# A change to a kernel

A Trainium2 kernel in raw Bass. Each change is traced through the code before it is run; then its result is given, and at the end why.

## The inputs

From the reference program:

~~~python
D_MODEL = 1024
BATCH = 1
SEQ = 1024
DEPTH = 1
DEC_BATCH = 8
DEC_SEQ = 1
PAST_LEN = 2048
PAGE_SIZE = 128
MLA_HEADS = 8
MLA_Q_RANK = 256
MLA_KV_RANK = 128
MLA_NOPE_DIM = 64
MLA_ROPE_DIM = 32
MLA_V_DIM = 64
MLA_LATENT = MLA_KV_RANK + MLA_ROPE_DIM
DIL_PATTERNS = ((128, 1), (512, 4), (2048, 16))
DIL_GROUP_HEADS = 4
DIL_HEADS = DIL_GROUP_HEADS * len(DIL_PATTERNS)
DIL_HEAD_DIM = 64
D_FF = 2816
ROPE_THETA = 10000.0
RMS_EPS = 1e-6
Q_BLOCK = 128
N_BRANCHES = 2
IN_SPLITS = (MLA_Q_RANK, MLA_KV_RANK, MLA_ROPE_DIM,
             DIL_HEADS * DIL_HEAD_DIM, DIL_HEADS * DIL_HEAD_DIM, DIL_HEADS * DIL_HEAD_DIM,
             N_BRANCHES * D_MODEL)
IN_COLS = sum(IN_SPLITS)
kernel_name = "mla_dilated_gated_macaron_step"
~~~

The reference program's inputs, by name, type and shape:

~~~text
x_prompt: float32 [1, 1024, 1024]
x_sample: float32 [8, 1, 1024]
cache_mla: float32 [1, 160, 128, 160]
cache_win0: float32 [1, 8, 128, 2, 4, 64]
cache_win1: float32 [1, 8, 512, 2, 4, 64]
cache_win2: float32 [1, 8, 2048, 2, 4, 64]
page_table: int32 [8, 16]
norm_ffn1: float32 [1, 1024]
ffn1_w_gate: float32 [1, 1024, 2816]
ffn1_w_up: float32 [1, 1024, 2816]
ffn1_w_down: float32 [1, 2816, 1024]
norm_mix: float32 [1, 1024]
w_in: float32 [1, 1024, 4768]
b_gate: float32 [1, 2048]
mla_q_norm: float32 [1, 256]
mla_kv_norm: float32 [1, 128]
mla_w_uq: float32 [1, 256, 768]
mla_w_uk: float32 [1, 128, 8, 64]
mla_w_uv: float32 [1, 128, 8, 64]
w_o_mla: float32 [1, 512, 1024]
w_o_dil: float32 [1, 256, 1024]
w_out: float32 [1, 1024, 1024]
norm_ffn2: float32 [1, 1024]
ffn2_w_gate: float32 [1, 1024, 2816]
ffn2_w_up: float32 [1, 1024, 2816]
ffn2_w_down: float32 [1, 2816, 1024]
norm_final: float32 [1024]
~~~

## The kernel

This version passes the check below. Parts that the changes do not touch are left out, as marked.

~~~python
from contextlib import ExitStack
import numpy as np
import concourse.bass as bass
from concourse import mybir
F32 = mybir.dt.float32
F32R = mybir.dt.float32r
BF16 = mybir.dt.bfloat16
U16 = mybir.dt.uint16
I32 = mybir.dt.int32
ALU = mybir.AluOpType
ACT = mybir.ActivationFunctionType
AX = mybir.AxisListType.X
P = 128
# ... lines 14 to 16 left out
NS = 8
# ... lines 18 to 27 left out
NG = 3
GH = 4
HD = 64
# ... lines 31 to 35 left out
MSCALE = float(96 ** -0.5)
DSCALE = float(HD ** -0.5)
# ... lines 38 to 42 left out
U_MIX = U_GATE + 16
U_OUT = U_MIX + KD
U_FFN2 = U_OUT + KD
N_UNIT = U_FFN2 + U_FFN
RING = 4
RAW = 2
UW = 1024
PW = 768
G_NORM = [0, 8, 16, 24]
G_Q, G_KV, G_BIAS = 32, 34, 35
N_GAIN = 51
N_DDS = NS + 2
N_DDX = N_DDS + 5
# ... lines 56 to 61 stand in the diff
    def by(self, instruction):
        instruction.then_inc(self.sem, 1)
        self.k += 1
        return self.base + self.k
    def loop(self, i, per):
        self.before = self.base + self.k
        self.base, self.k, self.per = i * per + self.before, 0, per
    def end(self, n):
        assert self.k == self.per, (self.k, self.per)
        self.base, self.k = self.before + n * self.per, 0
def build(nc, io):
    with ExitStack() as ctx:
        def sem(name):
            return ctx.enter_context(nc.semaphore(name))
# ... lines 76 to 89 left out
        st_max = sb("st_max", [P, 8])
# ... lines 91 to 101 left out
        def at(offset, name, shape, dt=F32):
            n = 4
            for s in shape[1:]:
                n *= s
            assert offset % 32 == 0 and offset + n <= ARENA, (name, offset, n)
            return nc.alloc_sbuf_tensor_at(name, shape, dt, offset=base + offset)
# ... lines 108 to 159 left out
        qabs = at(80640, "qabs", [P, NS, MH])
        q_rope = at(80896, "q_rope", [32, NS, MH])
        s_tmp = at(81152, "s_tmp", [NS * MH, NS])
        s_stat = at(81184, "s_stat", [NS * MH, 8])
        s_new = at(81216, "s_new", [NS * MH, NS])
        s_newT = at(81248, "s_newT", [NS, NS * MH])
        ckv_nat = at(81504, "ckv_nat", [NS, P])
        olat = at(82016, "olat", [P, NS, MH])
        dprobs = at(24576, "dprobs", [NS * MH, PAST])
        dprobsT = at(32768, "dprobsT", [P, NPG, NS * MH])
        olatT = at(36864, "olatT", [MH, NS * P])
# ... lines 171 to 189 stand in the diff
        comb = at(26112, "comb", [P, 2, 8, 256])
        od_hi = at(66048, "od_hi", [P, 2, TOK], F32R)
        od_lo = at(74304, "od_lo", [P, 2, TOK], F32R)
        m_hi = at(0, "m_hi", [P, KD, TOK], F32R)
        m_lo = at(33024, "m_lo", [P, KD, TOK], F32R)
        sgt = at(115616, "sgt", [P, 2, 2, TW])
        gated = at(121248, "gated", [P, TW])
        ps = ctx.enter_context(nc.psum_tensor("ps", [P, 8, 512], F32))
        x_landed = [sem(f"x_landed{t}") for t in range(NT)]
        norm_const_landed = sem("norm_const_landed")
        const_landed = sem("const_landed")
# ... lines 201 to 285 left out
        dd_pe = sem("dd_pe")
        dd_v = sem("dd_v")
        dd_act = sem("dd_act")
        dd_pool = sem("dd_pool")
        g_landed = [sem(f"g_landed{s}") for s in range(2)]
        gs_ready = sem("gs_ready")
        gmax_done = sem("gmax_done")
        gneg_done = sem("gneg_done")
        gp_done = sem("gp_done")
        gT_ready = sem("gT_ready")
        gT_even = sem("gT_even")
# ... lines 297 to 303 stand in the diff
        oa_ready = sem("oa_ready")
        od_hi_done = sem("od_hi_done")
        od_done = sem("od_done")
        sg_landed = [sem(f"sg_landed{s}") for s in range(2)]
        y_ready = sem("y_ready")
        g_mulA = sem("g_mulA")
        g_mulB = sem("g_mulB")
        merged = sem("merged")
        m_hi_done = sem("m_hi_done")
        m_ready = sem("m_ready")
        out_ready = sem("out_ready")
# ... lines 315 to 343 left out
        def group_tile(g, n):
            s, per = STRIDE[g], SEQ // P // STRIDE[g]
            first = n // per + (n % per) * P * s
            return slice(first, first + (P - 1) * s + 1, s)
# ... lines 348 to 354 left out
            return 3 * (c - 4) + t + 1
        N_VST = [sum(2 if j % 9 == 8 else 1 for j in range(s, 9 * NG, 2)) for s in range(2)]
        def n_rope_add(e):
            return 4 * (e // 3) + e % 3 + 1 + (e % 3 == 2)
        STEPS = [(h, i) for h in range(2) for i in range(8)]
        PT_GROUPS = []
        for s, (h, i) in enumerate(STEPS):
            for a in range(0, i + 1, 4):
                PT_GROUPS.append((s, a, min(4, i + 1 - a)))
        GROUP_OF = [[n for n, gr in enumerate(PT_GROUPS) if gr[0] == s] for s in range(16)]
        assert len(PT_GROUPS) == 24
        GSTEPS = [(g, n) for g in range(NG) for n in range(8)]
        def by_sequence(z):
            return z.rearrange("p (b x) -> p b x", x=136)[:, :, 0:MH].rearrange("p b h -> p h b")
        DD_N, DD_T, DD_X, DD_P, DD_LAST = 8, 9, 11, 13, 15
        DD_S = [ps[0:32, 6, 256:384], ps[0:32, 6, 384:512], ps[0:32, 7, 256:384]]
        win_in = [io["cache_win0"], io["cache_win1"], io["cache_win2"]]
        win_out = [io["win0_out"], io["win1_out"], io["win2_out"]]
        block = ctx.enter_context(nc.Block())
        @block.sync
        def _(sp):
            def load_unit(n, s):
                sp.dma_start(raw[:, s], io["wstream"][bass.ds(n, 1)].rearrange("a p c -> p (a c)")
                             ).then_inc(w_landed[s], 16)
            def shift_window(g, first, n):
                src = win_in[g][:, bass.ds(first + 1, n)].rearrange("b w k h e -> b w (k h e)")
                dst = win_out[g][:, bass.ds(first, n)].rearrange("b w k h e -> b w (k h e)")
                sp.dma_start(dst, src).then_inc(win_copied, 16)
            def load_x(t):
                sp.dma_start(x[:, :, tile(t)], io["xT"].rearrange("m p t -> p m t")[:, :, tile(t)]
                             ).then_inc(x_landed[t], 16)
            load_x(0)
            sp.dma_start(ones[:], io["ones"]).then_inc(norm_const_landed, 16)
            sp.dma_start(gains[:], io["gains"]).then_inc(norm_const_landed, 16)
# ... lines 389 to 392 left out
            for dst, src in ((ident, "ident"), (identb.bitcast(U16), "identb"), (masks.bitcast(U16), "masks"),
                             (rope_m, "rope_m"), (rope_c, "rope_c"), (rope_s, "rope_s"), (seq_mask, "seq_mask"),
                             (pages, "pages")):
                sp.dma_start(dst[:], io[src]).then_inc(const_landed, 16)
# ... lines 397 to 403 left out
            for n in range(4 * N2 + RAW, U_MIX):
                sp.wait_ge(split_done, n - RAW + 1)
                load_unit(n, n % RAW)
                if n == 4 * N2 + RAW + 1:
                    sp.wait_ge(down_evac, 2 + 24 * NPAIR)
                    sp.dma_start(io["x_mid"], x[:].rearrange("p m t -> p (m t)")).then_inc(x_kept, 16)
            sp.wait_ge(proj_ready, 96)
            sp.dma_start(pw_raw[:], io["pairw"][0]).then_inc(pw_landed, 16)
# ... lines 412 to 415 left out
            for p in range(4):
                with sp.Fori(0, 2 * NPG) as j:
                    page = sp.value_load(pages[0:1, bass.ds(j + 2 * NPG * p, 1)], min_val=0,
                                         max_val=io["cache_mla"].shape[1] - 1)
                    sp.dma_start(latn[:, bass.ds(j + 2 * NPG * p, 1), :],
                                 io["cache_mla"][0, bass.ds(page, 1)].rearrange("a p c -> p a c")
                                 ).then_inc(latn_landed[p], 16)
                if p < 3:
                    sp.wait_ge(pw_split, p + 1)
                    sp.dma_start(pw_raw[:], io["pairw"][p + 1]).then_inc(pw_landed, 16)
            sp.wait_ge(om_done, 9)
            sp.dma_start(wukT[:], io["wukT"]).then_inc(dec_landed, 16)
            sp.dma_start(wuv[:], io["wuv"]).then_inc(dec_landed, 16)
            def load_group(g):
                sp.dma_start(q_g[g % 2][:], io["q_T"][g].rearrange("c p t -> p c t")).then_inc(g_landed[g % 2], 16)
                sp.dma_start(k_g[g % 2][:], io["k_T"][g].rearrange("c p t -> p c t")).then_inc(g_landed[g % 2], 16)
                sp.dma_start(v_g[g % 2][:], io["v_sub"][g].rearrange("(n p) c -> p n c", p=P)
# ... lines 433 to 437 left out
            load_group(0)
            sp.wait_ge(snat_stored, 16 * 10)
            sp.wait_ge(latn_read, NS)
            for b in range(NS):
                sp.dma_start(q_b[:, b], io["q_nat"][b:b + 1].to_broadcast([P, NG * 256])).then_inc(kvd_landed[b], 16)
                for g, (w, d) in enumerate(GROUPS):
                    sp.dma_start(kv_d[:, g, b], win_in[g][b].rearrange("(i d) k h e -> d i (k h e)", d=d)[0]
                                 ).then_inc(kvd_landed[b], 16)
                if b == 1:
                    sp.wait_ge(om_done, 11)
                    for k, name in enumerate(("q_rows", "k_rows", "v_rows")):
# ... lines 449 to 467 stand in the diff
            sp.wait_ge(od_done, 5)
            for m in range(KD):
                for t in range(NT):
                    j = NT * m + t
                    if j >= 2:
                        sp.wait_ge(g_mulB, j - 1)
                    sp.dma_start(sgt[:, j % 2, :, 0:TILES[t][1]],
                                 io["gates"].rearrange("(a m) p t -> m p a t", a=2)[m][:, :, tile(t)]
                                 ).then_inc(sg_landed[j % 2], 16)
                if m == 1:
                    sp.wait_ge(od_done, 5)
                    sp.dma_start(x[:].rearrange("p m t -> p (m t)"), io["x_mid"]).then_inc(x_back, 16)
# ... lines 480 to 482 left out
            first = U_MIX + RAW + KD
            with sp.Fori(0, N1) as i:
                for k in range(4):
                    sp.wait_ge(split_done, 4 * i + (first + k - RAW + 1))
                    load_unit(4 * i + (first + k), (first + k) % RAW)
                shift_window(1, i * ROWS1, ROWS1)
            shift_window(0, 0, GROUPS[0][0] - 1)
            first += 4 * N1
            n_loop = (N_UNIT - first) // 4
            with sp.Fori(0, n_loop) as i:
                for k in range(4):
                    sp.wait_ge(split_done, 4 * i + (first + k - RAW + 1))
                    load_unit(4 * i + (first + k), (first + k) % RAW)
            for n in range(first + 4 * n_loop, N_UNIT):
                sp.wait_ge(split_done, n - RAW + 1)
                load_unit(n, n % RAW)
            for t in range(NT):
                sp.wait_ge(xn_done, 3 * 24 + KD * (t + 1))
                sp.dma_start(io["yT"].rearrange("m p t -> p m t")[:, :, tile(t)], x[:, :, tile(t)]
# ... lines 502 to 506 left out
        def _(pool):
# ... lines 508 to 527 left out
            def split_units(first, end):
                with pool.Fori(first // RING, end // RING) as i:
                    for k in range(RING):
                        split_unit(RING * i + k, k, 32 * i + 16 * (k // RAW + 1), RING * i + k - RING + 1)
            def split_straight(first, end):
                for n in range(first, end):
# ... lines 534 to 568 left out
            for b in range(NS):
                pool.wait_ge(kvd_landed[b], 64)
                if b >= 2:
                    pool.wait_ge(dd_v, b - 1)
                nc.gpsimd.tensor_tensor(qk_d[:, b % 2], kv_d[:, :, b, 0:256],
                                        q_b[:, b].rearrange("p (g c) -> p g c", g=NG), ALU.mult).then_inc(dd_pool, 1)
# ... lines 575 to 580 left out
        def _(pe):
            mm = nc.tensor.matmul
            def mm3(out, wh, wl, xh, xl, start, stop):
                a = mm(out, wh, xh, start=start, stop=False)
                mm(out, wh, xl, start=False, stop=False)
                return a, mm(out, wl, xh, start=False, stop=stop)
            def norm(q, t):
# ... lines 588 to 590 left out
                mm(ps[:, t, 0:TILES[t][1]], ones[:], acc[:, tile(t)], start=True, stop=True).then_inc(ss_ready, 1)
# ... lines 592 to 631 left out
            def ffn(w, n0, released):
# ... lines 633 to 635 left out
                with pe.Fori(0, (NPAIR - 1) // 2) as i:
                    for half in range(2):
                        s = 2 * half
                        n = 12 * i + (n0 + 4 + 6 * half)
                        gate_up(4 * i + (f0 + 2 + 2 * half), 0, n, s, 2)
                        gate_up(4 * i + (f0 + 3 + 2 * half), 1, n + 2, (s + 2) % 4, 2)
                        down(2 * i + (p0 + half), half, n + 4, s)
# ... lines 643 to 674 left out
            for g in range(NG):
# ... lines 676 to 678 left out
                for i in range(9):
# ... lines 680 to 682 left out
                    cols = group_tile(g, i) if i < 8 else slice(TOK - P, TOK)
                    out = ps[:, 6 + j % 2, 0:256]
                    for k in range(KD):
# ... lines 686 to 688 left out
                        a = mm(out, u_hi[:, k, cols], wh, start=k == 0, stop=False)
                        mm(out, u_lo[:, k, cols], wh, start=False, stop=False)
                        b = mm(out, u_hi[:, k, cols], wl, start=False, stop=k == KD - 1)
# ... lines 692 to 694 left out
                if g == 1:
                    pe.wait_ge(small_sq, 3)
                    pe.wait_ge(dve_read, n_dve_read(15, 2))
                    for t in range(NT):
                        mm(ps[:, t, 0:TILES[t][1]], ones[:], stage[:, 0, tile(t)], start=True, stop=False)
                        mm(ps[:, t, 0:TILES[t][1]], ones[:], stage[:, 1, tile(t)], start=False, stop=True
                           ).then_inc(small_ss, 1)
                    for t in range(NT):
                        mm(ps[:, 3 + t, 0:TILES[t][1]], ones[:], stage[:, 2, tile(t)], start=True, stop=True
# ... lines 704 to 723 left out
            with pe.Fori(0, 4) as i:
# ... lines 725 to 738 left out
                for c in range(2):
                    half = slice(512 * c, 512 * c + 512)
                    _, last = mm3(ps[:, 6 + c, :], pw_hi[:, 512:640], pw_lo[:, 512:640],
                                  ckv_hi[:, half], ckv_lo[:, half], True, True)
# ... lines 743 to 745 left out
                for n in range(8):
                    out = ps[:, n // 4, (n % 4) * P:(n % 4 + 1) * P]
                    cols = slice(n * P, n * P + P)
                    mm(out, ckv_hi[:, cols], pw_hi[:, 640:768], start=True, stop=False)
                    mm(out, ckv_lo[:, cols], pw_hi[:, 640:768], start=False, stop=False)
                    last = mm(out, ckv_hi[:, cols], pw_lo[:, 640:768], start=False, stop=True)
# ... lines 752 to 755 left out
                def scores(s):
# ... lines 757 to 759 left out
                    for a in range(0, n + 1, 4):
# ... lines 761 to 763 left out
                        last = mm(ps[:, bank, 0:w], qT[h][0:96, n * P:(n + 1) * P],
                                  kT[h][0:96, a * P:a * P + w], start=True, stop=not diag)
                        if diag:
                            last = mm(ps[:, bank, w - P:w], identb[:], masks[:, P:2 * P], start=False, stop=True)
# ... lines 768 to 777 left out
                def values(s):
# ... lines 779 to 783 left out
                    for k in range(n + 1):
                        last = mm(ps[:, 6 + s % 2, 0:HD], probsT[:, s % 2, k * P:(k + 1) * P],
                                  v_pair[:, k, h * HD:(h + 1) * HD], start=k == 0, stop=k == n)
# ... lines 787 to 822 left out
            for h in range(MH):
                last = mm(ps[:, 0, h * NS:(h + 1) * NS], wukT[:, h * P:(h + 1) * P], qs_all[0:64, h],
# ... lines 825 to 828 left out
            for u in range(4 * NS):
# ... lines 830 to 835 left out
                mm(out, z_hi[:, z], lt_hi[:, u % 4], start=b == 0, stop=False)
                mm(out, z_lo[:, z], lt_hi[:, u % 4], start=False, stop=False)
                mm(out, z_hi[:, z], lt_lo[:, u % 4], start=False, stop=False)
                mm(out, z_rope[:, z], krm[:, u % 4], start=False, stop=b == NS - 1).then_inc(lat_read, 1)
            mm(ps[0:64, 4, 0:NS], qabs[:].rearrange("p b h -> p (b h)"), ckv_s[:], start=True, stop=False)
            dm.by(mm(ps[0:64, 4, 0:NS], q_rope[:].rearrange("p b h -> p (b h)"), kr_s[:], start=False, stop=True))
# ... lines 842 to 850 left out
            for b in range(NS):
                out = ps[0:MH, b // 4, (b % 4) * P:(b % 4 + 1) * P]
                heads = slice(b * MH, (b + 1) * MH)
                mm(out, s_newT[:, heads], ckv_nat[:], start=True, stop=False)
                for j in range(NPG):
                    last = mm(out, dprobsT[:, j, heads], latn[:, b * NPG + j, 0:P], start=False, stop=j == NPG - 1)
# ... lines 857 to 862 left out
            for h in range(MH):
                last = mm(ps[(h % 2) * 64:(h % 2) * 64 + 64, 3 + h % 2, (h // 2) * NS:(h // 2 + 1) * NS],
                          wuv[:, h * 64:(h + 1) * 64], olat[:, :, h], start=True, stop=True)
            dm.by(last)
            dd = Tally(dd_pe)
            def dsampled(s):
                if s == DD_T:
                    pe.wait_ge(dd_v, N_DDS)
                    for g in range(NG):
                        last = nc.tensor.transpose(DD_S[g], s_d[:, g], ident[:])
                    dd.by(last)
                if s == DD_P:
                    pe.wait_ge(dd_v, N_DDP)
                    for g in range(NG):
                        last = nc.tensor.transpose(ps[:, 6, 256 + g * 32:256 + (g + 1) * 32], p_d[:, g],
                                                   ident[0:32, 0:32])
# ... lines 879 to 895 stand in the diff
                    pe.wait_ge(g_landed[g % 2], 48 * (g // 2 + 1))
                if s >= 2:
                    pe.wait_ge(gp_done, s - 1)
                two = prev_tile(g, n)
                w = 2 * P if two else P
                k0 = (n - 1 if two else n) * P
                mask = masks[:, 0:2 * P] if two else masks[:, 2 * P:3 * P] if g == 2 else masks[:, P:2 * P]
                for j in range(GH):
                    h = SLOT_HEAD[j]
                    rows = slice(64 * (h % 2), 64 * (h % 2) + 64)
                    out = ps[:, 2 * (s % 2) + j // 2, 256 * (j % 2):256 * (j % 2) + w]
                    mm(out, q_g[g % 2][rows, h // 2, n * P:(n + 1) * P], k_g[g % 2][rows, h // 2, k0:k0 + w],
                       start=True, stop=False)
                    last = mm(out, identb[:], mask, start=False, stop=True)
                last.then_inc(gs_ready, 1)
            def gtransposes(s):
# ... lines 912 to 914 left out
                for half in range(2):
                    if s >= 1:
                        pe.wait_ge(gT_odd if half else gT_even, s)
                    for j in range(2 * half, 2 * half + 2):
                        for k in range(2 if two else 1):
                            c = 256 * (j % 2) + k * P
                            last = nc.tensor.transpose(ps[:, 4 + half, c:c + P],
                                                       gprobs[:, s % 2, 256 * j + k * P:256 * j + k * P + P], ident[:])
                    last.then_inc(gT_ready, 1)
            def gvalues(s):
                g, n = GSTEPS[s]
                two = prev_tile(g, n)
                pe.wait_ge(gT_even, s + 1)
                pe.wait_ge(gT_odd, s + 1)
                if s >= 2:
                    pe.wait_ge(go_kept, s - 1)
                for j in range(GH):
                    h = SLOT_HEAD[j]
                    for k in range(2 if two else 1):
                        kt = n - 1 + k if two else n
                        last = mm(ps[:, 6 + s % 2, j * HD:(j + 1) * HD],
                                  gprobsT[:, s % 2, 256 * j + k * P:256 * j + k * P + P],
                                  v_g[g % 2][:, kt, h * HD:(h + 1) * HD], start=k == 0, stop=k == (1 if two else 0))
                last.then_inc(go_ready, 1)
            pe.wait_ge(om_done, 11)
            gscores(0)
            for s in range(24):
                dsampled(s)
                if s < 23:
                    gscores(s + 1)
                if s > 0:
                    gvalues(s - 1)
                gtransposes(s)
            gvalues(23)
            pe.wait_ge(cb_v, N_CBV)
            for c in range(2):
                for n in range(8):
                    last = nc.tensor.transpose(ps[:, 2 * c + n // 4, (n % 4) * P:(n % 4 + 1) * P],
                                               comb[:, 0, n, c * P:(c + 1) * P], ident[:])
                    if n % 4 == 3:
                        last.then_inc(oa_ready, 1)
            pe.wait_ge(od_done, 5)
            for m in range(KD):
                n = U_MIX + m
# ... lines 959 to 998 left out
        def _(act):
# ... lines 1000 to 1007 left out
            def root(q, t):
# ... lines 1009 to 1011 left out
                A(rstd[:, tile(t)], ps[:, t, 0:TILES[t][1]], ACT.Sqrt, bias=eps[:], scale=1.0 / D
# ... lines 1013 to 1065 left out
            def ffn(w):
# ... lines 1067 to 1069 left out
                with act.Fori(0, (NPAIR - 1) // 2) as i:
                    for half in range(2):
                        for c in range(2):
                            hidden(4 * i + (f0 + 2 + 2 * half + c), c, 1 - half, 2 * i + (p0 + 1 + half))
# ... lines 1074 to 1076 left out
            def store_roped(c):
                g, w = divmod(c - 4, 4)
                act.wait_ge(rope_add, 4 * (c - 4) + 4)
                dst = io["q_T"] if w < 2 else io["k_T"]
# ... lines 1081 to 1107 left out
            def store_v(j):
                g, i = divmod(j, 9)
                act.wait_ge(v_evac, j + 1)
                if i < 8:
                    act.dma_start(io["v_sub"][g, i * P:(i + 1) * P], v_stage[:, j % 2]).then_inc(v_stored[j % 2], 16)
                else:
                    src = v_stage[120:128, j % 2]
                    act.dma_start(io["v_rows"].rearrange("(b h) (g e) -> b g h e", h=GH, g=NG)[:, g],
                                  src.rearrange("b (h e) -> b h e", h=GH)).then_inc(v_stored[j % 2], 16)
# ... lines 1117 to 1126 left out
            for k in range(2):
                for t in range(NT):
                    act.wait_ge(small_ss, 3 * k + t + 1 if k == 0 else 6)
                    dst = rq[:, tile(t)] if k == 0 else stage[:, 0, tile(t)]
                    A(dst, ps[:, 3 * k + t, 0:TILES[t][1]], ACT.Sqrt, bias=eps[:], scale=1.0 / (256 if k == 0 else P)
# ... lines 1132 to 1135 left out
            act.dma_start(io["ckv_T"], ckv[:]).then_inc(lat_stored, 16)
            act.dma_start(io["kr_T"], kr[64:96, :]).then_inc(lat_stored, 16)
            act.wait_ge(snat_evac, 3)
            nat = samp_nat[:].rearrange("b (g w) p -> b g (w p)", g=NG)
            act.dma_start(io["q_nat"].rearrange("b (g c) -> b g c", g=NG), nat[:, :, 0:256]).then_inc(snat_stored, 16)
            for g in range(NG):
                act.dma_start(win_out[g][:, GROUPS[g][0] - 1, 0].rearrange("b h e -> b (h e)"), nat[:, g, 256:512]
                              ).then_inc(snat_stored, 16)
                for name, c in (("q_rows", 0), ("k_rows", 256)):
                    act.dma_start(io[name].rearrange("(b h) (g e) -> b g h e", h=GH, g=NG)[:, g],
                                  nat[:, g, c:c + 256].rearrange("b (h e) -> b h e", h=GH)).then_inc(snat_stored, 16)
            P0 = 3 * N_CHUNK
            A0 = n_act_read(15, 2)
            with act.Fori(0, 4) as i:
                for k in range(4):
# ... lines 1151 to 1155 left out
                    for t in range(NT):
                        w = TILES[t][1]
                        act.wait_ge(proj_ready, 12 * i + (P0 + 3 * k + t + 1))
                        A(stage[:, slot, tile(t)], ps[:, 3 * (k % 2) + t, 0:w], ACT.Sigmoid,
                          bias=bias_col[:, k % 2:k % 2 + 1]).then_inc(act_read, 1)
                    act.wait_ge(act_read, 12 * i + (A0 + 3 * k + 3))
                    act.dma_start(io["gates"][bass.ds(4 * i + k, 1)].rearrange("a p t -> p (a t)"),
# ... lines 1163 to 1179 left out
            with act.Fori(0, 4) as i:
# ... lines 1181 to 1195 left out
                for s in range(16):
# ... lines 1197 to 1199 left out
                    A(probs[:, s % 2, 0:w], ps[:, 2 * (s % 2):2 * (s % 2) + 2, :].rearrange("p a c -> p (a c)")[:, 0:w],
                      ACT.Exp, bias=st_negm[:, s % 8:s % 8 + 1], scale=MSCALE,
                      accum_out=st_den[:, s % 8:s % 8 + 1]).then_inc(probs_done, 1)
# ... lines 1203 to 1218 left out
            da.by(A(dprobs[:], ps[0:64, 0:4, :].rearrange("p a c -> p (a c)"), ACT.Exp,
                    bias=s_stat[:, 3:4], scale=MSCALE, accum_out=s_stat[:, 4:5]))
            da.by(A(s_stat[:, 5:6], s_stat[:, 0:1], ACT.Exp, bias=s_stat[:, 3:4], scale=MSCALE))
# ... lines 1222 to 1228 left out
            def dsampled(s):
                if s == DD_X:
                    act.wait_ge(dd_v, N_DDX)
                    for g in range(NG):
                        dda.by(A(p_d[:, g], DD_S[g], ACT.Exp, bias=n_d[:, 5:6], scale=DSCALE,
                                 accum_out=n_d[:, 6 + g:7 + g]))
                    dda.by(A(n_d[:, 10:13], n_d[:, 0:3], ACT.Exp, bias=n_d[:, 5:6], scale=DSCALE,
                             accum_out=n_d[:, 9:10]))
            def gcopy_odd(s):
                two = prev_tile(*GSTEPS[s])
                act.wait_ge(gT_ready, 2 * s + 2)
                w = 256 if two else P
                A(gprobsT[:, s % 2, 512:1024].rearrange("p (j c) -> p j c", j=2)[:, :, 0:w],
                  ps[:, 5, :].rearrange("p (j c) -> p j c", j=2)[:, :, 0:w], ACT.Copy).then_inc(gT_odd, 1)
            act.wait_ge(om_done, 11)
            for s in range(24):
                dsampled(s)
                two = prev_tile(*GSTEPS[s])
                w = 256 if two else P
                act.wait_ge(gneg_done, s + 1)
# ... lines 1249 to 1256 stand in the diff
            gcopy_odd(23)
            act.wait_ge(cb_v, 3)
            A(wgt[:], wgt[:], ACT.Exp).then_inc(cb_act, 1)
            for c in range(4):
                act.wait_ge(oa_ready, c + 1)
                A(od_hi[:, c // 2, (c % 2) * 512:(c % 2) * 512 + 512], ps[:, c, :], ACT.Copy).then_inc(od_hi_done, 1)
            A(od_hi[:, :, SEQ:TOK], osd[:], ACT.Copy).then_inc(od_hi_done, 1)
            for j in range(NT * KD):
                m, t = divmod(j, NT)
                act.wait_ge(merged, j + 1)
                A(m_hi[:, m, tile(t)], m32[:, j % 3, 0:TILES[t][1]], ACT.Copy).then_inc(m_hi_done, 1)
# ... lines 1268 to 1271 left out
        def _(dve):
# ... lines 1273 to 1276 left out
            def normalize(q, t, m):
# ... lines 1278 to 1285 left out
                V.scalar_tensor_tensor(dst, x[:, m, tile(t)], gains[:, G_NORM[q] + m:G_NORM[q] + m + 1],
                                       rstd[:, tile(t)], ALU.mult, ALU.mult).then_inc(xn_done, 1)
# ... lines 1288 to 1314 left out
            def hidden(f, c, par):
                for t in range(NT):
# ... lines 1317 to 1322 left out
                    V.tensor_tensor(h32[:, b, 0:w], ps[:, 3 + t, 0:w], silu[:, b, 0:w], ALU.mult).then_inc(h_mul, 1)
# ... lines 1324 to 1326 left out
            def add_down_block(p, j, m, t):
                dve.wait_ge(down_ready, 24 * p + (j + 2))
                V.scalar_tensor_tensor(x[:, m, tile(t)], ps[:, 6 + j % 2, 0:TILES[t][1]], 0.5, x[:, m, tile(t)],
                                       ALU.mult, ALU.add).then_inc(down_evac, 1)
# ... lines 1331 to 1333 left out
            def ffn(w):
# ... lines 1335 to 1337 left out
                with dve.Fori(0, (NPAIR - 1) // 2) as i:
                    for half in range(2):
                        for c in range(2):
                            hidden(4 * i + (f0 + 2 + 2 * half + c), c, 1 - half)
                        add_down(2 * i + (p0 + half))
# ... lines 1343 to 1347 left out
            for c in range(3, N_CHUNK):
                for t in range(NT):
# ... lines 1350 to 1352 left out
                    if c == 3:
# ... lines 1354 to 1356 left out
                        kt.by(V.tensor_tensor(rot[r, t % 2, 0:w], ps[0:32, bank, 0:w], rope_m[0:32, tile(t)], ALU.mult))
                        n = kt.by(V.tensor_tensor(swapped[r, t % 2, 0:w], ps[32:64, bank, 0:w], rope_m[32:64, tile(t)],
                                                  ALU.mult))
# ... lines 1360 to 1368 left out
                    V.tensor_tensor(rot[:, e % 2, 0:w], ps[:, bank, 0:w], rope_c[:, tile(t)], ALU.mult
                                    ).then_inc(dve_read, 1)
                    V.tensor_tensor(swapped[:, e % 2, 0:w], swapped[:, e % 2, 0:w], rope_s[:, tile(t)], ALU.mult
# ... lines 1372 to 1394 left out
            for k in range(2):
                r = rq[:] if k == 0 else stage[:, 0]
                for t in range(NT):
# ... lines 1398 to 1400 left out
                    for c in range(2 if k == 0 else 1):
                        z = cq[:, c, tile(t)] if k == 0 else ckv[:, tile(t)]
                        col = (G_Q if k == 0 else G_KV) + c
                        st.by(V.scalar_tensor_tensor(z, z, gains[:, col:col + 1], r[:, tile(t)], ALU.mult, ALU.mult))
# ... lines 1405 to 1417 left out
            with dve.Fori(0, 4) as i:
                mt.loop(i, 12)
                for h in range(2):
                    for t in range(NT):
# ... lines 1422 to 1426 left out
                        mt.by(V.tensor_tensor(ra[r, 0:w], ps[64:96, bank, 0:w], rope_m[64:96, tile(t)], ALU.mult))
                        n = mt.by(V.tensor_tensor(rb[r, 0:w], ps[96:128, bank, 0:w], rope_m[96:128, tile(t)], ALU.mult))
# ... lines 1429 to 1437 left out
                def row_max(s):
# ... lines 1439 to 1441 left out
                    V.tensor_reduce(st_max[:, s % 8:s % 8 + 1],
# ... lines 1443 to 1445 left out
                    V.tensor_scalar(st_negm[:, s % 8:s % 8 + 1], st_max[:, s % 8:s % 8 + 1], -MSCALE, None, ALU.mult
                                    ).then_inc(negmax_done, 1)
                def keep_o(s):
# ... lines 1449 to 1452 left out
                    V.tensor_scalar(o_pair[:, n, h * HD:(h + 1) * HD], ps[:, 6 + s % 2, 0:HD],
                                    st_rden[:, s % 8:s % 8 + 1], None, ALU.mult).then_inc(o_kept, 1)
# ... lines 1455 to 1468 left out
                for c in range(2):
                    half = slice(512 * c, 512 * c + 512)
                    dve.wait_ge(oT_ready, 2 * i + (c + 1))
                    V.tensor_scalar(om_hi[:, bass.ds(i, 1), half], ps[:, 4 + c:5 + c, :], 1.0, None, ALU.mult
                                    ).then_inc(om_hi_done, 1)
                    dve.wait_ge(om_hi_done, 2 * i + (c + 1))
                    V.tensor_tensor(om_lo[:, bass.ds(i, 1), half], ps[:, 4 + c:5 + c, :],
                                    om_hi[:, bass.ds(i, 1), half].bitcast(F32), ALU.subtract).then_inc(om_done, 1)
            mt.end(4)
# ... lines 1478 to 1497 left out
            dv.by(V.tensor_tensor(s_tmp[:], ps[0:64, 4, 0:NS], seq_mask[:], ALU.mult))
# ... lines 1499 to 1506 left out
            dv.by(V.tensor_scalar(s_stat[:, 3:4], s_stat[:, 2:3], -MSCALE, None, ALU.mult))
# ... lines 1508 to 1512 left out
            dv.by(V.tensor_scalar(s_new[:], seq_mask[:], s_stat[:, 5:6], s_stat[:, 7:8], ALU.mult, ALU.mult))
            dv.by(V.tensor_scalar(dprobs[:], dprobs[:], s_stat[:, 7:8], None, ALU.mult))
# ... lines 1515 to 1526 left out
            d = Tally(dd_v)
            def dsampled(s):
                if s < NS:
                    dve.wait_ge(dd_pool, s + 1)
                    d.by(V.tensor_reduce(s_d[:, :, s * GH:(s + 1) * GH],
                                         qk_d[:, s % 2].rearrange("p g (h e) -> p g h e", h=GH), axis=AX, op=ALU.add))
                if s == DD_N:
                    dve.wait_ge(qd_landed, 16 * 3)
                    n = d.by(V.tensor_tensor(qk_n[:], u_d[:, 0], u_d[:, 1], ALU.mult))
                    dve.wait_ge(dd_v, n)
                    d.by(V.tensor_reduce(n_d[:, 0:3], qk_n[:].rearrange("p (g e) -> p g e", g=NG), axis=AX,
                                         op=ALU.add))
                    assert d.k == N_DDS
                if s == DD_X - 1:
                    dve.wait_ge(dd_pe, 1)
                    for g in range(NG):
                        d.by(V.tensor_reduce(n_d[:, 3 + g:4 + g], DD_S[g], axis=AX, op=ALU.max))
                    dve.wait_ge(dd_v, d.k)
                    n = d.by(V.tensor_reduce(n_d[:, 13:14], n_d[:, 0:6], axis=AX, op=ALU.max))
                    dve.wait_ge(dd_v, n)
                    n = d.by(V.tensor_scalar(n_d[:, 5:6], n_d[:, 13:14], -DSCALE, None, ALU.mult))
                    assert n == N_DDX, n
                if s == DD_P - 1:
                    dve.wait_ge(dd_act, 4)
                    n = d.by(V.tensor_reduce(n_d[:, 14:15], n_d[:, 6:10], axis=AX, op=ALU.add))
                    dve.wait_ge(dd_v, n)
                    n = d.by(V.reciprocal(n_d[:, 15:16], n_d[:, 14:15]))
                    dve.wait_ge(dd_v, n)
                    n = d.by(V.tensor_scalar(n_d[:, 0:3], n_d[:, 10:13], n_d[:, 15:16], None, ALU.mult))
                    dve.wait_ge(dd_v, n)
                    for g in range(NG):
                        d.by(V.tensor_scalar(diag_d[:, g], ident[0:32, 0:32], n_d[:, g:g + 1], None, ALU.mult))
                    n = d.by(V.tensor_scalar(p_d[:], p_d[:], n_d[:, 15:16], None, ALU.mult))
                    assert n == N_DDP, n
# ... lines 1561 to 1588 stand in the diff
                dve.wait_ge(gT_ready, 2 * s + 1)
                V.tensor_copy(gprobsT[:, s % 2, 0:512].rearrange("p (j c) -> p j c", j=2)[:, :, 0:w],
                              ps[:, 4, :].rearrange("p (j c) -> p j c", j=2)[:, :, 0:w]).then_inc(gT_even, 1)
            gmax(0)
            for s in range(24):
                if s < 23:
                    gmax(s + 1)
                if s > 0:
                    gkeep(s - 1)
                gcopy_even(s)
                dsampled(s)
# ... lines 1600 to 1611 left out
            for g in range(NG):
                n = c.by(V.tensor_tensor(recs[:, g, :, 260:264], recs[:, g, :, 260:264], wgt[:, g], ALU.mult))
# ... lines 1614 to 1620 left out
            for g in range(NG):
                n = c.by(V.tensor_tensor(wgt[:, g], wgt[:, g], dsum[:, 0], ALU.mult))
            dve.wait_ge(cb_v, n)
            for g in range(NG):
                n = c.by(V.tensor_tensor(comb[:, min(g, 1)].rearrange("p n (j e) -> p n j e", j=GH),
                                         recs[:, g, :, 0:256].rearrange("p n (j e) -> p n j e", j=GH),
                                         wgt[:, g].unsqueeze(3).to_broadcast([P, 8, GH, HD]), ALU.mult))
# ... lines 1628 to 1632 left out
            for k in range(4):
                dve.wait_ge(od_hi_done, k + 1)
                half = slice((k % 2) * 512, (k % 2) * 512 + 512)
                V.tensor_tensor(od_lo[:, k // 2, half], ps[:, k, :], od_hi[:, k // 2, half].bitcast(F32), ALU.subtract
# ... lines 1637 to 1645 left out
            for j in range(NT * KD):
# ... lines 1647 to 1655 left out
                V.tensor_tensor(m32[:, j % 3, 0:w], ps[:, bank, 0:w], sgt[:, j % 2, 0, 0:w], ALU.mult).then_inc(g_mulA, 1)
                V.tensor_tensor(gated[:, 0:w], ps[:, bank + 1, 0:w], sgt[:, j % 2, 1, 0:w], ALU.mult).then_inc(g_mulB, 1)
# ... lines 1658 to 1678 left out
def weight_stream(w):
# ... lines 1680 to 1715 left out
    w_dil = w["w_o_dil"][0].reshape(GH, HD, D)[SLOT_HEAD].reshape(GH * HD, D)
# ... lines 1717 to 1735 left out
def tables():
    pos = np.concatenate([np.arange(SEQ), np.full(NS, PAST)]).astype(np.float32)
    def angles(dim):
        half = dim // 2
        inv = np.power(np.float32(10000.0), -np.arange(half, dtype=np.float32) * np.float32(2.0) / np.float32(dim))
        a = (pos[None, :] * inv[:, None].astype(np.float32)).astype(np.float32)
        return np.cos(a), np.sin(a)
    c, s = angles(HD)
# ... lines 1744 to 1756 left out
SCRATCH = {
    "q_T": (NG, 2, P, SEQ), "gates": (16, P, TOK), "x_mid": (P, KD * TOK), "rec": (NG, SEQ, 264), "q_nat": (NS, NG * 256),
    "q_rows": (NS * GH, NG * HD), "k_rows": (NS * GH, NG * HD), "v_rows": (NS * GH, NG * HD),
}
OUTPUTS = {
    "yT": (KD, P, TOK), "k_T": (NG, 2, P, SEQ), "v_sub": (NG, SEQ, 256), "ckv_T": (P, TOK), "kr_T": (32, TOK),
    "win0_out": (NS, 128, 2, GH, HD), "win1_out": (NS, 512, 2, GH, HD), "win2_out": (NS, 2048, 2, GH, HD),
}
def kernel(**inputs):
# ... lines 1766 to 1786 left out
    io = {}
    for name, a in arrays.items():
        io[name] = nc.dram_tensor(f"in_{name}", a.shape, mybir.dt.from_np(a.dtype), kind="ExternalInput").ap()
    for name, shape in SCRATCH.items():
        io[name] = nc.dram_tensor(f"scratch_{name}", shape, F32, kind="Internal").ap()
    for name, shape in OUTPUTS.items():
        io[name] = nc.dram_tensor(f"out_{name}", shape, F32, kind="ExternalOutput").ap()
    build(nc, io)
# ... lines 1795 to 1799 left out
    for g, (win, _) in enumerate(GROUPS):
# ... lines 1801 to 1805 left out
        kv = np.stack([k[SEQ - keep:].reshape(keep, GH, HD), v[SEQ - keep:].reshape(keep, GH, HD)], axis=1)
# ... lines 1807 to 1810 left out
~~~

## The check

Each version is built for the chip and then run in the instruction-level simulator with its race detector on. The run must end, and the outputs must be finite and agree with the reference within bounds. A version can fail by a data race, a semaphore race, a deadlock, NaN or inf, wrong values, a read of memory that it has not written, or a refusal by the build. The simulator fills memory that was never written with NaN and refuses most reads of bytes that still belong to an earlier tile. The race detector takes semaphore waits and drains, with what follows from them, as order. Queue order serves between TensorE's matmuls and transposes, except in the row-tile case below; on another engine it does not order a compute instruction's write after an earlier compute instruction's read, whatever the distance. It also counts as data races, when nothing orders them, two engines on one PSUM bank and 32-partition quadrant, reads included; two matmuls from different row tiles of one tiling mode into one bank and quadrant; and two Pool instructions in which different Q7 cores both read or both write the same 16 partitions, the cores being counted from each operand's start partition. A wait on an engine's compute instruction covers its earlier compute instructions. Most reads of SBUF or PSUM bytes last written under another tensor's name are refused, padding included.

## Change 1, to the kernel above

~~~diff
--- before.py
+++ after.py
@@ -56,6 +56,7 @@
 N_DDP = N_DDX + 7
 N_DDV = N_DDP + 5
 N_CBV = 17
+NREC = 8
 class Tally:
     def __init__(self, sem):
         self.sem, self.base, self.k = sem, 0, 0
@@ -171,19 +172,19 @@
         kv_d = at(115616, "kv_d", [P, NG, NS, 512])
         q_b = at(164768, "q_b", [P, NS, NG * 256])
         qk_d = at(189344, "qk_d", [P, 2, NG, 256])
-        u_d = at(69760, "u_d", [NS * GH, 3, NG * HD])
-        n_d = at(72064, "n_d", [NS * GH, 16])
-        qk_n = at(72128, "qk_n", [NS * GH, NG * HD])
-        s_d = at(72896, "s_d", [P, NG, NS * GH])
-        p_d = at(73280, "p_d", [NS * GH, NG, P])
-        pT_d = at(74816, "pT_d", [P, NG, NS * GH])
-        diag_d = at(75200, "diag_d", [NS * GH, NG, NS * GH])
+        u_d = at(73984, "u_d", [NS * GH, 3, NG * HD])
+        n_d = at(76288, "n_d", [NS * GH, 16])
+        qk_n = at(76352, "qk_n", [NS * GH, NG * HD])
+        s_d = at(77120, "s_d", [P, NG, NS * GH])
+        p_d = at(77504, "p_d", [NS * GH, NG, P])
+        pT_d = at(79040, "pT_d", [P, NG, NS * GH])
+        diag_d = at(79424, "diag_d", [NS * GH, NG, NS * GH])
         q_g = [at(24576 * s, f"q_g{s}", [P, 2, SEQ]) for s in range(2)]
         k_g = [at(24576 * s + 8192, f"k_g{s}", [P, 2, SEQ]) for s in range(2)]
         v_g = [at(24576 * s + 16384, f"v_g{s}", [P, 8, 256]) for s in range(2)]
         gprobs = at(49152, "gprobs", [P, 2, 1024])
         gprobsT = at(57344, "gprobsT", [P, 2, 1024])
-        rec = at(65536, "rec", [P, 4, 264])
+        rec = at(65536, "rec", [P, NREC, 264])
         recs = at(123872, "recs", [P, NG, 8, 264])
         wgt = at(25344, "wgt", [P, NG, 8, 4])
         dsum = at(25728, "dsum", [P, 2, 8, 4])
@@ -297,7 +298,7 @@
         gT_odd = sem("gT_odd")
         go_ready = sem("go_ready")
         go_kept = sem("go_kept")
-        rec_stored = [sem(f"rec_stored{s}") for s in range(4)]
+        rec_stored = [sem(f"rec_stored{s}") for s in range(NREC)]
         recs_landed = sem("recs_landed")
         cb_v = sem("cb_v")
         cb_act = sem("cb_act")
@@ -449,19 +450,19 @@
                         sp.dma_start(u_d[:, k], io[name]).then_inc(qd_landed, 16)
                     load_group(1)
             def load_records(g):
-                for k in range(4):
-                    sp.wait_ge(rec_stored[k], 16 * (6 if g == 2 else 4))
+                for k in range(NREC):
+                    sp.wait_ge(rec_stored[k], 16 * (3 if g == 2 else 2))
                 sp.dma_start(recs[:, g], io["rec"][g].rearrange("(n p) c -> p n c", p=P)).then_inc(recs_landed, 16)
             for s, (g, n) in enumerate(GSTEPS):
                 sp.wait_ge(go_kept, s + 1)
                 if s == 8:
                     load_group(2)
-                if s == DD_LAST + 2:
+                if s == DD_LAST + 5:
                     sp.wait_ge(dd_v, N_DDV)
                     for unit in (U_MIX, U_MIX + 1):
                         load_unit(unit, unit % RAW)
-                sp.dma_start(io["rec"][g][group_tile(g, n)], rec[:, s % 4]).then_inc(rec_stored[s % 4], 16)
-                if s == 20:
+                sp.dma_start(io["rec"][g][group_tile(g, n)], rec[:, s % NREC]).then_inc(rec_stored[s % NREC], 16)
+                if s == DD_LAST + 6:
                     load_records(0)
                     load_records(1)
             load_records(2)
@@ -879,17 +880,19 @@
                     dd.by(last)
                 if s == DD_LAST:
                     pe.wait_ge(dd_v, N_DDP + 1)
-                    out = ps[0:64, 7, 384:416]
-                    for g in range(NG):
-                        mm(out, u_d[:, 2, g * HD:(g + 1) * HD], diag_d[:, g], start=g == 0, stop=False,
-                           skip_group_check=True)
-                    for b in range(NS):
-                        for h in range(GH):
-                            r = b * GH + h
+                    for h in range(2):
+                        for g in range(NG):
+                            mm(ps[64 * h:64 * h + 64, 7, 384:416], u_d[:, 2, g * HD:(g + 1) * HD], diag_d[:, g],
+                               start=g == 0, stop=False, skip_group_check=True)
+                if DD_LAST <= s < DD_LAST + 4:
+                    for b in range(2 * (s - DD_LAST), 2 * (s - DD_LAST) + 2):
+                        for c in range(2):
+                            r = b * GH + 2 * c
                             for g in range(NG):
-                                last = mm(out[:, r:r + 1], kv_d[:, g, b, 256 + h * HD:256 + (h + 1) * HD],
-                                          pT_d[:, g, r:r + 1], start=False, stop=g == NG - 1, skip_group_check=True)
-                    dd.by(last)
+                                last = mm(ps[:, 7, 384 + r:386 + r], kv_d[:, g, b, 256 + c * P:256 + (c + 1) * P],
+                                          pT_d[:, g, r:r + 2], start=False, stop=g == NG - 1, skip_group_check=True)
+                    if s == DD_LAST + 3:
+                        dd.by(last)
             def gscores(s):
                 g, n = GSTEPS[s]
                 if n == 0:
@@ -1249,8 +1252,8 @@
                 for j in range(GH):
                     last = A(gprobs[:, s % 2, 256 * j:256 * j + w],
                              ps[:, 2 * (s % 2) + j // 2, 256 * (j % 2):256 * (j % 2) + w], ACT.Exp,
-                             bias=rec[:, s % 4, 256 + j:257 + j], scale=DSCALE,
-                             accum_out=rec[:, s % 4, 260 + j:261 + j])
+                             bias=rec[:, s % NREC, 256 + j:257 + j], scale=DSCALE,
+                             accum_out=rec[:, s % NREC, 260 + j:261 + j])
                 last.then_inc(gp_done, 1)
                 if s > 0:
                     gcopy_odd(s - 1)
@@ -1561,28 +1564,29 @@
                 if s == DD_LAST - 1:
                     dve.wait_ge(dd_pe, 2)
                     d.by(V.tensor_copy(pT_d[:].rearrange("p g r -> p (g r)"), ps[:, 6, 256:256 + NG * 32]))
-                if s == DD_LAST + 1:
+                if s == DD_LAST + 4:
                     dve.wait_ge(dd_pe, 3)
                     for h in range(GH):
                         j = SLOT_HEAD.index(h)
+                        half = 64 * (h % 2)
                         n = d.by(V.tensor_copy(osd[64 * (j % 2):64 * (j % 2) + 64, j // 2],
-                                               ps[0:64, 7, 384:416].rearrange("p (b h) -> p h b", h=GH)[:, h]))
+                                               ps[half:half + 64, 7, 384:416].rearrange("p (b h) -> p h b", h=GH)[:, h]))
                     assert n == N_DDV, n
             def gmax(s):
                 two = prev_tile(*GSTEPS[s])
                 w = 256 if two else P
                 dve.wait_ge(gs_ready, s + 1)
-                if s >= 4:
-                    dve.wait_ge(rec_stored[s % 4], 16 * (s // 4))
+                if s >= NREC:
+                    dve.wait_ge(rec_stored[s % NREC], 16 * (s // NREC))
                 V.tensor_reduce(st_max[:, 4 * (s % 2):4 * (s % 2) + 4],
                                 ps[:, 2 * (s % 2):2 * (s % 2) + 2, :].rearrange("p a (j c) -> p (a j) c", j=2)[:, :, 0:w],
                                 axis=AX, op=ALU.max).then_inc(gmax_done, 1)
                 dve.wait_ge(gmax_done, s + 1)
-                V.tensor_scalar(rec[:, s % 4, 256:260], st_max[:, 4 * (s % 2):4 * (s % 2) + 4], -DSCALE, None, ALU.mult
+                V.tensor_scalar(rec[:, s % NREC, 256:260], st_max[:, 4 * (s % 2):4 * (s % 2) + 4], -DSCALE, None, ALU.mult
                                 ).then_inc(gneg_done, 1)
             def gkeep(s):
                 dve.wait_ge(go_ready, s + 1)
-                V.tensor_copy(rec[:, s % 4, 0:256], ps[:, 6 + s % 2, 0:256]).then_inc(go_kept, 1)
+                V.tensor_copy(rec[:, s % NREC, 0:256], ps[:, 6 + s % 2, 0:256]).then_inc(go_kept, 1)
             def gcopy_even(s):
                 two = prev_tile(*GSTEPS[s])
                 w = 256 if two else P
~~~

### Trace

**Step 1, the hunks in order.**
- `NREC = 8` is new.
- `u_d`, `n_d`, `qk_n`, `s_d`, `p_d`, `pT_d`, `diag_d` each move up 4224 bytes. `rec` grows from 4 to 8 slots at 65536.
- `rec_stored` goes from 4 to 8 semaphores.
- SP: `load_records` waits for 16*2 or 16*3. The unit loads move from s=17 to s=20, and the first record loads from s=20 to s=21. Slots become s % NREC.
- PE `dsampled`: the diagonal matmuls now write partitions 0-63 and 64-127 of bank 7, columns 384:416. The cached-value matmuls are 128 partitions wide, two columns at a time, spread over s=15..18. `dd.by` comes at s=18.
- ACT: the `rec` slot is s % 8.
- DVE: the `osd` copies move from s=16 to s=19 and read partition half 64*(h%2). `gmax` and `gkeep` use eight slots.

**Step 2, arena bytes.** `rec` takes 8*264*4 = 8448 bytes and ends at 73984. `u_d` adds 2304 to 76288, `n_d` 64 to 76352, `qk_n` 768 to 77120, `s_d` 384 to 77504, `p_d` 1536 to 79040, `pT_d` 384 to 79424, `diag_d` 384 to 79808. All offsets are multiples of 32, and the end lies below `qabs` at 80640. The place of `osd` and of some earlier buffers is left out. The later overlays `od_hi` (66048..74304) and `od_lo` (74304..82560) are written only after `oa_ready`, which follows `cb_v`, after DVE has finished its `osd` copies.

**Step 3, record ring.** Can a slot be overwritten while its store still reads it? `gmax(8)` waits `rec_stored[0]` >= 16, `gmax(16)` waits for 32, and `gmax(23)` waits `rec_stored[7]` >= 32. These are the first writes of each reuse, and ACT and `gkeep` follow them through `gneg_done` and `go_ready`.

At s=21 `load_records` waits for 32 on every slot. Groups 0 and 1 are steps 0..15, two stores per slot. A third store on a slot is issued only after `go_kept` for a step whose `gmax` already saw 32, so the third increment cannot stand in for the second. The last load waits for 48, with 24/8 = 3 stores per slot. The counts agree.

**Step 4, SP order and deadlock.** `recs` (123872..149216) overlays `kv_d` (115616..164768). Are the `kv_d` reads finished? At s=20 SP waits `dd_v` N_DDV. DVE reaches it in iteration 19 after `dd_pe` 3, which PE gives at s=18. The load follows at s=21. DVE iteration 19 needs only `gmax(20)`, which needs the store of step 12. No cycle appears in these lines. The full semaphore count cannot be formed from the printed code.

**Step 5, head arithmetic.** For pair c, the stationary operand holds heads 2c and 2c+1, landing on partitions 0-63 and 64-127. Columns r and r+1 are those heads. DVE reads half 64*(h%2) at column h of each batch, which is the matching block. The diagonal term is placed in both halves. With M=128 and N=2 the operands are legal, so the layout itself is sound.

**Step 6, who shares bank 7 during s=15..18?** `gvalues(s)` writes `ps[:, 6 + s % 2, ...]` and `gkeep(s)` reads the same bank on DVE, all 128 partitions. Odd steps use bank 7. PE iteration s runs `dsampled(s)`, `gscores(s+1)`, `gvalues(s-1)`, `gtransposes(s)`. DVE iteration s runs `gmax(s+1)`, `gkeep(s-1)`, `gcopy_even(s)`, `dsampled(s)`.

At s=15 PE waits `dd_v` N_DDP + 1, the `pT_d` copy of DVE iteration 14. It comes after `gkeep(13)`, so bank 7 is free. At s=16 no newer bank 7 read exists, since `gvalues(15)` comes after `dsampled(16)`. Both of these hold.

**Step 7, s=17.** `gvalues(15)` in PE iteration 16 fills bank 7, and its `go_ready` 16 releases `gkeep(15)`, which reads `ps[:, 7, 0:256]`. PE then runs `gtransposes(16)` and enters `dsampled(17)`, whose branch has no wait, writing `ps[:, 7, 400:408]` on all partitions. Does any wait in between cover `gkeep(15)`?
- `gtransposes(16)` waits `gT_even` 16, which is `gcopy_even(15)` in DVE iteration 15, before `gkeep(15)` in iteration 16.
- `gT_odd` 16 comes from ACT iteration 16, which knows DVE only through `gneg_done` 17, or `gmax(16)`, again iteration 15.
- `gscores(17)` waits `gp_done` 16. `gvalues(15)` waits `go_kept` 14.
- Lines 912-914 of `gtransposes` are left out. The softmax result it needs, `gp_done` 17, also reaches only `gmax(16)`.

Nothing printed orders the DVE read before the PE write. The Trainium skill's PSUM page says any two engines in one bank and 32-partition quadrant collide, even at disjoint columns. This is a bank conflict.

**Step 8, s=18.** `gtransposes(17)` waits `gT_even` 17, i.e. `gcopy_even(16)`, issued after `gkeep(15)`. `gkeep(16)` reads bank 6. The conflict is confined to s=17.

**Step 9, accumulation across iterations.** Does the open sum in 384:416 survive `gvalues(15)`? That function uses `start=k == 0` in bank 7. The Trainium skill's PSUM page states that such a matmul clears the written bits of the whole 2 KiB bank in the quadrants written, leaving data. Batches 0..3 are complete by then. For batches 4,5 at s=17 and 6,7 at s=18, the first `start=False` matmul finds clear bits and overwrites, dropping the diagonal term of the new token's value. The results stay finite but are wrong for `osd` columns 16..31. Formerly diagonal and cached terms ran in one unbroken stretch.

**Step 10, the DVE copies at s=19.** `gkeep(18)` is bank 6, and `dd_pe` 3 covers the PE writes. PE's next bank 7 write is `gvalues(19)` in iteration 20. `gvalues(19)` needs `gT_even` 20, which is `gcopy_even(19)`, issued just before `dsampled(19)` on DVE, and `go_kept` 18. The `osd` reads of bank 7 are therefore uncovered there too: a second bank conflict of the same kind.

**Step 11, weighing.** Two faults are independent: unordered DVE reads against PE writes in bank 7 (s=17 and around s=19), and the lost new-token term for batches 4..7. The race detector should meet the first while the program runs, before outputs are compared. The forecast is a data race, with wrong values behind it.

Verdict before the run: it fails with a data race (chance of passing: 3 in 100).

### Result

The version failed with a data race.

~~~text
PsumBankConflict: PSUM bank conflict (core 0): DVE READ(ps) and the earlier PE WRITE(ps) both use PSUM bank 7, partitions 0-31, and nothing orders them: the earlier instruction is PE instruction #9735 and engine DVE is only synchronized with PE instructions through #9723.
Prior Instruction I-6668 :  PE Matmult out=[dt.float32@ps_set+3988:[[4096, 128], [1, 2]]] in=[dt.float32@pT_d_122_set+52:[[96, 128], [1, 2]], dt.float32@kv_d_114_set+6912:[[12288, 128], [1, 128]]] start_tensor_calc=False stop_tensor_calc=False tile_size=(128, 128) tile_position=(0, 0) 
Current Instruction I-13089 : DVE TensorCopy wait:S[go_ready]>=16 out=[dt.float32@rec_132_set+1848:[[2112, 128], [1, 256]]] in=[dt.float32@ps_set+3584:[[4096, 128], [1, 256]]]  update:S[go_kept]++1
~~~

## Trying a fix

Step 7 found it: I-13089 is `gkeep(15)` (`go_ready` 16, slot 7 at 1848); #9735 is the cached-value matmul of `dsampled(17)`, whose 3988 is column 404, batch 5. Bank 7 also carries the faults of steps 9 and 10; all three are mended.

~~~diff
--- before.py
+++ after.py
@@ -881,9 +881,13 @@
                 if s == DD_LAST:
                     pe.wait_ge(dd_v, N_DDP + 1)
+                if DD_LAST <= s < DD_LAST + 4:
+                    if s == DD_LAST + 2:
+                        pe.wait_ge(go_kept, s - 1)
+                    r0 = 2 * GH * (s - DD_LAST)
                     for h in range(2):
                         for g in range(NG):
-                            mm(ps[64 * h:64 * h + 64, 7, 384:416], u_d[:, 2, g * HD:(g + 1) * HD], diag_d[:, g],
+                            mm(ps[64 * h:64 * h + 64, 7, 384 + r0:384 + r0 + 2 * GH],
+                               u_d[:, 2, g * HD:(g + 1) * HD], diag_d[:, g, r0:r0 + 2 * GH],
                                start=g == 0, stop=False, skip_group_check=True)
-                if DD_LAST <= s < DD_LAST + 4:
                     for b in range(2 * (s - DD_LAST), 2 * (s - DD_LAST) + 2):
                         for c in range(2):
@@ -1565,5 +1569,5 @@
                     dve.wait_ge(dd_pe, 2)
                     d.by(V.tensor_copy(pT_d[:].rearrange("p g r -> p (g r)"), ps[:, 6, 256:256 + NG * 32]))
-                if s == DD_LAST + 4:
+                if s == DD_LAST + 3:
                     dve.wait_ge(dd_pe, 3)
                     for h in range(GH):
~~~

`go_kept` 16 puts `gkeep(15)` before the writes of step 17, and it needs only `gscores(17)` and `gvalues(15)`, already issued. Each step now opens and closes its own eight columns, so no clear falls inside a sum. The `osd` copies in DVE iteration 18 precede `gT_even` 20, which `gvalues(19)` awaits. `dd_pe` still ends at 3. What remains is the moved buffers and later overlays in left-out lines, a moderate risk. Chance of passing: 84 in 100.

The patched version passed the check.

The passing run confirms that the reported pair is ordered; it was not run on a chip. The patch cures the fault. It gives up some overlap: `dsampled(17)` waits for `gkeep(15)`, and six diagonal matmuls become 24. No run tested the re-seeding or the moved `osd` copies alone. "it needs only `gscores(17)` and `gvalues(15)`" is false: DVE queue order also puts `gmax(17)` first, which waits for `rec_stored[1]` 32, and `gcopy_even(15)`.

## Why change 1 failed

The deciding rule is the checker's, stated in the check and on the PSUM page of the Trainium skill: two engines on one PSUM bank and quadrant need an order, even at disjoint columns.

Before the change the whole sum ran at s = 15 behind `pe.wait_ge(dd_v, N_DDP + 1)`, which follows `gkeep(13)`. The `osd` copies in DVE iteration 16 came before the `gT_even` 18 that `gvalues(17)` awaits.

On a chip. Overlapping accesses of this kind raise `PSUM_COLLISION` and can return wrong reads.

The trace in hindsight. The forecast of a data race was right. Step 7 decided it, and the message settles that nothing in the left-out lines 912-914 orders the pair.

Step 4 is false in "DVE iteration 19 needs only `gmax(20)`": it also needs `gkeep(18)` with `go_ready` 19 and `gcopy_even(19)` with `gT_ready` 39.

Step 9 is false in "`osd` columns 16..31": those are columns 16 to 31 of the PSUM sum. `osd` takes 8 per copy, and batches 4 to 7 are hit.

Step 10 is incomplete in "`dd_pe` 3 covers the PE writes": `gvalues(17)` writes bank 7 in PE iteration 18 after the matmul that signals `dd_pe` 3. The `go_ready` wait of `gkeep(17)` orders the `osd` copies after it. The finding about `gvalues(19)` stands.

The faults of steps 9 and 10 follow from the code, but no run showed either.

To carry over. When a PSUM accumulation is spread over loop iterations in a bank that another product also uses, check that each part is ordered with every access of another engine to that bank and quadrant, directly or through what follows from the waits. Check the read of the finished sum in the same way against the next write there. Check also for a start matmul in between that clears the bank's written bits in those quadrants.
